# A change to a kernel

A Trainium2 kernel in Tile. Each change is traced through the code before it is run; then its result is given, and at the end why.

## The inputs

From the reference program:

~~~python
D_MODEL = 1024
BATCH = 1
SEQ = 2048
DEPTH = 1
GRID_W = 64
CTX_LEN = 256
D_MIX = D_MODEL
F_WIDTH = D_MIX // 4
N_FGROUPS = 4
FGROUP_DIM = F_WIDTH // N_FGROUPS
SSD_WIDTH = D_MIX - F_WIDTH
SSD_HEAD_DIM = 64
SSD_HEADS = SSD_WIDTH // SSD_HEAD_DIM
SSD_GROUPS = 4
HEADS_PER_GROUP = SSD_HEADS // SSD_GROUPS
D_STATE = 128
BC_WIDTH = SSD_GROUPS * D_STATE
CONV_DIM = SSD_WIDTH + 2 * BC_WIDTH
D_CONV = 7
CHUNK = 128
XBC_OFF = F_WIDTH + SSD_WIDTH
IN_WIDTH = XBC_OFF + CONV_DIM + 2 * SSD_HEADS
D_FF = -(-8 * D_MODEL // (3 * 256)) * 256
N_MOD = 6
EPS = 1e-6
kernel_name = 'fourier_ssd_hybrid_prefix_block'
_drawn_inputs = setup_inputs
def setup_inputs(seed: int = 0) -> dict:
    key = jax.random.key(seed)
    ks = jax.random.split(key, 24)
    nrm = lambda k, shape, fan_in: jax.random.normal(k, shape, jnp.float32) * fan_in ** -0.5
    gain = lambda k, n: 1.0 + 0.05 * jax.random.normal(k, (DEPTH, n), jnp.float32)
    dt0 = jnp.exp(jax.random.uniform(ks[10], (DEPTH, 2, SSD_HEADS), jnp.float32)
                  * (math.log(0.1) - math.log(0.001)) + math.log(0.001))
    return {
        'x': jax.random.normal(ks[0], (BATCH, SEQ, D_MODEL), jnp.float32),
        'c': jax.random.normal(ks[1], (BATCH, D_MODEL), jnp.float32),
        'ctx': jax.random.normal(ks[2], (BATCH, CTX_LEN, D_MODEL), jnp.float32),
        'c_ctx': jax.random.normal(ks[3], (D_MODEL,), jnp.float32),
        'w_ada': nrm(ks[4], (DEPTH, D_MODEL, N_MOD * D_MODEL), D_MODEL),
        'b_ada': 0.01 * jax.random.normal(ks[5], (DEPTH, N_MOD * D_MODEL), jnp.float32),
        'g_pre_mix': gain(ks[6], D_MODEL),
        'g_post_mix': gain(ks[7], D_MODEL),
        'g_pre_ffn': gain(ks[8], D_MODEL),
        'g_post_ffn': gain(ks[9], D_MODEL),
        'w_in': nrm(ks[11], (DEPTH, D_MODEL, IN_WIDTH), D_MODEL),
        'conv_w': nrm(ks[12], (DEPTH, CONV_DIM, D_CONV), D_CONV),
        'conv_b': 0.01 * jax.random.normal(ks[13], (DEPTH, CONV_DIM), jnp.float32),
        'dt_bias': dt0 + jnp.log(-jnp.expm1(-dt0)),
        'a_log': jnp.log(jax.random.uniform(ks[14], (DEPTH, 2, SSD_HEADS), jnp.float32, 1.0, 16.0)),
        'd_skip': 1.0 + 0.1 * jax.random.normal(ks[15], (DEPTH, SSD_HEADS), jnp.float32),
        'g_ssd': gain(ks[16], SSD_WIDTH),
        'w_out': nrm(ks[17], (DEPTH, D_MIX, D_MODEL), D_MIX),
        'w_gate': nrm(ks[18], (DEPTH, D_MODEL, D_FF), D_MODEL),
        'w_up': nrm(ks[19], (DEPTH, D_MODEL, D_FF), D_MODEL),
        'w_down': nrm(ks[20], (DEPTH, D_FF, D_MODEL), D_FF),
    }
def setup_inputs(seed=0):
    import zlib
    import numpy as np
    out = dict(_drawn_inputs(seed))
    spreads = {}
    factors = {'ctx': 5.439, 'c_ctx': 3.494, 'b_ada': 3.351, 'conv_b': 8.0, 'd_skip': 27.769}
    for name, (base, spread) in spreads.items():
        noise = np.random.default_rng([zlib.crc32(name.encode()), seed]).standard_normal(out[name].shape)
        drawn = base * np.exp(spread * noise) if base else spread * noise
        out[name] = __import__('jax').numpy.asarray(drawn.astype(out[name].dtype))
    for name, factor in factors.items():
        out[name] = (out[name] * factor).astype(out[name].dtype)
    return out
~~~

## The kernel

This version passes the check below. Parts that the changes do not touch are left out, as marked.

~~~python
# ... lines 1 to 5 stand in the diff
from concourse import mybir
from concourse._compat import with_exitstack
F32 = mybir.dt.float32
F32R = mybir.dt.float32r
BF16 = mybir.dt.bfloat16
I32 = mybir.dt.int32
AF = mybir.ActivationFunctionType
ALU = mybir.AluOpType
PSUM = bass.MemoryType.PSUM
DRAM = bass.MemoryType.DRAM
P = 128
D = 1024
KD = D // P
SEQ = 2048
CTX = 256
NCH = SEQ // P
HALF = 1024
ROW = 64
UF0, Z0, X0, B0, C0, DT0 = 0, 256, 1024, 1792, 2304, 2816
XB, BB, CB, ZB = 6, 4, 4, 6
NH = 12
HD = 64
NG = 4
HPG = 3
GW = HPG * HD
# ... lines 31 to 43 stand in the diff
    dft1 = np.zeros((2, HD, 2, 2, HD))
    f = np.arange(HD)
    ang = 2 * np.pi * ((f[:, None] * f[None, :]) % HD) / HD
    s = 1.0 / math.sqrt(SEQ * HD)
    for g in range(2):
# ... lines 49 to 55 stand in the diff
    l1 = np.arange(P)[None, None, None, :]
    a2 = 2 * np.pi * ((n1 * (16 * l1 + p + 4 * q)) % SEQ) / SEQ
    k_f = np.stack([np.cos(a2), np.sin(a2)], axis=3).astype(np.float32)
    return {"k_c": np.ascontiguousarray(k_c), "k_f": np.ascontiguousarray(k_f)}
@with_exitstack
def fourier_ssd_block(ctx, tc, a, dbg=None):
    nc = tc.nc
    V, S, G, T = nc.vector, nc.scalar, nc.gpsimd, nc.tensor
    dma = nc.sync.dma_start
    put = nc.scalar.dma_start
    stop_after = (dbg or {}).get("stop")
    x_d = a["x"].rearrange("b t d -> (b t) d")
# ... lines 68 to 70 left out
    w_out = a["w_out"].rearrange("l d c -> (l d) c")
# ... lines 72 to 75 left out
    cp = ctx.enter_context(tc.tile_pool(name="cp", bufs=1))
    dp = ctx.enter_context(tc.tile_pool(name="dp", bufs=1, space=DRAM))
    pm = ctx.enter_context(tc.tile_pool(name="pm", bufs=2, space=PSUM))
    ap = ctx.enter_context(tc.tile_pool(name="ap", bufs=2))
    wp = ctx.enter_context(tc.tile_pool(name="wp", bufs=2))
    gs = ExitStack()
    g_ = gs.enter_context(tc.tile_pool(name="g", bufs=2))
    px = gs.enter_context(tc.tile_pool(name="px", bufs=2, space=PSUM))
    def mm():
        return pm.tile([P, 2, 512], F32, tag="mm", name="mm")
    def pair():
        return px.tile([P, 2, 512], F32, tag="y", name="y", bufs=1)
    def bank():
        return px.tile([P, 512], F32, tag="a", name="a")
    def act(slot, dt=F32R, shape=(P, KD, 512)):
        return ap.tile(list(shape), dt, tag=slot, name="act" + slot)
    def scratch(name, shape):
        return dp.tile(shape, F32, tag=name, name=name)
    def wsplit(src, shape):
        raw = wp.tile(shape, F32, tag="raw", name="raw", bufs=4)
        dma(raw, src)
        hi = wp.tile(shape, F32R, tag="hi", name="hi")
        S.copy(hi, raw)
# ... lines 99 to 128 stand in the diff
        n = len(src)
        ssq = pool.tile([P, 4], F32, tag="ssq", name="ssq")
        xt = []
        for t in range(n):
            xx = pool.tile([P, D], F32, tag=tags[t], name="xt", bufs=4 if tags[t] == "xt" else 2)
            dma(xx, src[t])
            xt.append(xx)
        for t in range(n):
            jk = pool.tile([P, D], BF16, tag="v", name="junk")
            S.activation(jk, xt[t], AF.Square, accum_out=ssq[:, t : t + 1])
        rstd = rsqrt_cols(pool, ssq[:, 0:n], n, 1.0 / D)
        for t in range(n):
            V.tensor_scalar(xt[t], xt[t], rstd[:, t : t + 1], None, ALU.mult)
        return xt
    def modulate_split(pool, xt, hi, lo, scol, shcol, psum):
        n = len(xt)
        w = n * P
        for k in range(KD):
            ps = psum()
            for t in range(n):
                T.transpose(ps[:, t * P : (t + 1) * P], xt[t][:, k * P : (k + 1) * P], ident)
            v = pool.tile([P, 512], F32, tag="v", name="v")
            S.activation(v[:, 0:w], ps[:, 0:w], AF.Identity, bias=shcol[:, k : k + 1], scale=scol[:, k : k + 1])
            V.tensor_copy(hi[:, k, 0:w], v[:, 0:w])
            V.tensor_tensor(lo[:, k, 0:w], v[:, 0:w], hi[:, k, 0:w].bitcast(F32), op=ALU.subtract)
    def section_rows(sec, i=0):
        base = 0 if sec == 2 else sec * HALF + i * 512
        src = ctx_d if sec == 2 else x_d
# ... lines 157 to 161 left out
    pt = bank()
# ... lines 163 to 171 left out
    pt = bank()
# ... lines 173 to 175 left out
    gpre, gssd, convb, bcol = vcol[:, 0:8], vcol[:, 8:14], vcol[:, 14:28], vcol[:, 28:44]
# ... lines 177 to 182 left out
    dsk = cp.tile([P, NH], F32, name="dsk")
# ... lines 184 to 186 left out
    c4 = g_.tile([P, KD, 4], F32R, tag="lh", name="c4", bufs=1)
# ... lines 188 to 190 left out
    xt0 = None
    for kp in range(KD // 2):
# ... lines 193 to 197 left out
        for kk in range(2):
# ... lines 199 to 213 left out
    pt = bank()
# ... lines 215 to 220 left out
    V.tensor_tensor(mlo, mlo, bcol.unsqueeze(2).to_broadcast([P, 16, 2]), op=ALU.add)
# ... lines 222 to 226 left out
    mods_d = [scratch(f"mod{i}", [1, D]) for i in range(4)]
    def ada_steps():
        for i in range(4):
            acc = g_.tile([P, D], F32, tag="adacc", name="adacc", bufs=1)
            for kb in range(KD):
                wa = wp.tile([P, D], F32, tag="raw", name="adaw", bufs=4)
# ... lines 233 to 239 left out
            br = wp.tile([1, D], F32, tag="raw", name="br", bufs=4)
# ... lines 241 to 246 left out
            if i != 1:
                gr = wp.tile([1, D], F32, tag="raw", name="gr", bufs=4)
                dma(gr, a[{0: "g_post_mix", 2: "g_pre_ffn", 3: "g_post_ffn"}[i]])
                if i == 2:
                    V.scalar_tensor_tensor(br, br, 1.0, gr, ALU.add, ALU.mult)
                else:
                    V.tensor_tensor(br, br, gr, op=ALU.mult)
            dma(mods_d[i], br)
# ... lines 255 to 260 stand in the diff
    xtok_d = [scratch(f"xtok{h}", [8 if h < 2 else 2, P, XB * P]) for h in range(3)]
    btok_d = [scratch(f"btok{h}", [8 if h < 2 else 2, P, BB * P]) for h in range(3)]
    bT_d = [scratch(f"bT{h}", [BB, P, HALF]) for h in range(2)]
    cT_d = [scratch(f"cT{h}", [CB, P, HALF]) for h in range(2)]
    szT_d = [scratch(f"szT{h}", [ZB, P, HALF]) for h in range(2)]
    ufT_d = [[scratch(f"ufT{h}{j}", [P, HALF]) for j in range(2)] for h in range(2)]
    fT_d = [scratch(f"fT{j}", [P, SEQ]) for j in range(2)]
    hin_d = [scratch(f"hin{c}", [P, NH * HD]) for c in range(NCH)]
    def project(w, acts):
        hi, lo = w
        ps = mm()
        for i, (xh, xl, n) in enumerate(acts):
            for k in range(KD):
                for j, (wt, xx) in enumerate(((hi, xh), (hi, xl), (lo, xh))):
                    T.matmul(ps[:, i, 0:n], wt[:, k, :], xx[:, k, 0:n],
                             start=k == 0 and j == 0, stop=k == KD - 1 and j == 2)
        return ps.rearrange("p a b -> p (a b)")
    def dt_section(acts, sec):
        nch = 8 if sec < 2 else 2
        c0 = 8 * sec
        n24 = nch * 24
        raw = g_.tile([P, KD, 24], F32, tag="v", name="dtraw")
        dma(raw, w_in[:, :, DT0 : DT0 + 24])
        w48 = g_.tile([P, KD, 48], F32R, tag="lh", name="w48", bufs=1)
        S.copy(w48[:, :, 0:24], raw)
        V.tensor_tensor(w48[:, :, 24:48], raw, w48[:, :, 0:24].bitcast(F32), op=ALU.subtract)
        ps = pair()
        for i, (xh, xl, n) in enumerate(acts):
# ... lines 289 to 293 left out
        sb = g_.tile([48, HALF], F32, tag="tok", name="dt_sb")
        S.copy(sb[:, 0 : nch * P], ps[0:48].rearrange("p a b -> p (a b)")[:, 0 : nch * P])
        dtp = g_.tile([P, 6, 192], F32, tag="dtp", name="dtp", bufs=1)
# ... lines 297 to 300 left out
        def v3(t):
            return t.rearrange("p (c h) -> p c h", h=24)
        pt = bank()
# ... lines 304 to 307 left out
        S.activation(u, u, AF.Sigmoid, scale=-1.0)
        V.tensor_scalar(z, u, -1.0, 2.0, ALU.mult, ALU.add)
        V.reciprocal(z, z)
        V.tensor_tensor(z, u, z, op=ALU.mult)
        V.tensor_tensor(u, z, z, op=ALU.mult)
# ... lines 313 to 321 left out
        V.tensor_tensor(v3(da), v3(dt), b24(aneg), op=ALU.mult)
        yield
        ps = bank()
# ... lines 325 to 327 left out
        T.matmul(ps[:, n24 : 2 * n24], ones, da, start=True, stop=True)
        ac = q
        V.tensor_copy(ac, ps[:, 0:n24])
        V.tensor_tensor(z, ps[:, n24 : 2 * n24], ac, op=ALU.subtract)
        S.activation(z, z, AF.Exp)
        V.tensor_tensor(scs[:, c0 : c0 + nch, :].rearrange("p c h -> p (c h)"), z, dt, op=ALU.mult)
# ... lines 334 to 339 stand in the diff
            yield
            pt = bank()
            at = g_.tile([96, 2, P], F32, tag="v", name="dt_at")
            for i in range(2):
                T.transpose(pt[0:96, i * P : (i + 1) * P], ac[:, i * 96 : (i + 1) * 96], ident)
            V.tensor_copy(at.rearrange("r i q -> r (i q)"), pt[0:96, 0 : 2 * P])
# ... lines 346 to 349 left out
        acc = g_.tile([P, HALF], F32, tag="acc", name="acc")[:, 0:n]
# ... lines 351 to 363 left out
        st = g_.tile([P, HALF], F32, tag="tok", name="tok")[:, 0:n]
# ... lines 365 to 371 left out
    def column_block(kind, j, sec, ps):
# ... lines 373 to 377 left out
        elif kind == "B":
            acc = conv(ps, n, row, XB + j)
            if sec < 2:
                put(bT_d[sec][j], acc)
            return lambda: to_tokens(acc, n, btok_d[sec], j)
        elif kind == "C":
            put(cT_d[sec][j], conv(ps, n, row, XB + BB + j))
        elif kind == "z":
# ... lines 386 to 391 stand in the diff
            put(ufT_d[sec][j], uf)
    off = {"u": UF0, "z": Z0, "x": X0, "B": B0, "C": C0}
    def hb(t, n=HD):
        return t.unsqueeze(2).to_broadcast([P, t.shape[1], n])
    def heads(t):
        return t.rearrange("p (h e) -> p h e", e=HD)
    def weighted(ci, d, xt):
        xd = g_.tile([P, NH * HD], F32, tag="xd", name="xd", bufs=1)
        G.tensor_tensor(heads(xd), heads(xt), hb(scs[:, ci, d * NH : (d + 1) * NH]), op=ALU.mult)
        return xd
    def chunk_state(ci, d, xd, bt, h_prev, h):
        es = slice(d * NH, (d + 1) * NH)
        if h_prev is not None:
            G.tensor_tensor(heads(h), heads(h_prev), hb(hdec[:, ci, es]), op=ALU.mult)
        for hh in range(2):
            ps = bank()
            for gg in range(2):
                g = 2 * hh + gg
                T.matmul(ps[:, gg * GW : (gg + 1) * GW], bt[:, g * P : (g + 1) * P], xd[:, g * GW : (g + 1) * GW],
                         start=True, stop=True)
            hv = h[:, hh * 2 * GW : (hh + 1) * 2 * GW]
            if h_prev is None:
                V.tensor_copy(hv, ps[:, 0 : 2 * GW])
            else:
                V.tensor_tensor(hv, hv, ps[:, 0 : 2 * GW], op=ALU.add)
        return h
    def new_h():
        return g_.tile([P, NH * HD], F32, tag="h", name="h")
    hstate = {"f": None, "b": None}
    hbfin_d = scratch("hbfin", [P, NH * HD])
    def load_tok(c):
        sec, i = (2, c - NCH) if c >= NCH else divmod(c, 8)
        xt = g_.tile([P, NH * HD], F32, tag="l_x", name="l_x")
        dma(xt, xtok_d[sec][i])
        bt = g_.tile([P, BB * P], F32, tag="l_b", name="l_b")
        dma(bt, btok_d[sec][i])
        return xt, bt
# ... lines 429 to 440 left out
            h = g_.tile([P, NH * HD], F32, tag="dtp", name="hc", bufs=1)
# ... lines 442 to 503 left out
                gg = g_.tile([P, 4, 256], F32, tag="acc", name="gg")
# ... lines 505 to 516 left out
    blocks = light[:2]
# ... lines 518 to 522 left out
    def prep_section(sec, i, slot, xt=None, tags=("xt",) * 4):
        s = 1 if sec == 2 else 0
        if xt is None:
            xt = load_norm(g_, section_rows(sec, i), tags)
        hi, lo = act(slot), act(slot)
        modulate_split(g_, xt, hi, lo, scc[:, s, :], shc[:, s, :], bank)
        return hi, lo, len(xt) * P
    ada = ada_steps()
    fnet = iter(())
    wq = {}
    def want(bi):
        if bi < len(blocks) and bi not in wq and blocks[bi][0] != "dt":
# ... lines 535 to 727 stand in the diff
        src = w_down[2 * fp * P : 2 * (fp + 1) * P, n * 512 : (n + 1) * 512]
        return src.rearrange("(f p) c -> p f c", p=P), [P, 2, 512]
    stream = []
    for _ in order:
        stream += [up_src(i, f) for f in range(NF) for i in range(2)]
        stream += [down_src(n, fp) for n in range(2) for fp in range(NF // 2)]
    ready = {}
    pos = [0]
    def fetch(n):
        for i in range(pos[0], min(pos[0] + n, len(stream))):
            if i not in ready:
                ready[i] = wsplit(*stream[i])
    def next_w():
# ... lines 741 to 746 stand in the diff
        rs = rsqrt_cols(p3, ss, 4, 1.0 / D)
        for t in range(4):
            x2 = p3.tile([P, D], F32, tag="xt", name="fx", bufs=4)
            dma(x2, x2_d[4 * b + t])
            V.scalar_tensor_tensor(os_[t], os_[t], rs[:, t : t + 1], gffn, ALU.mult, ALU.mult)
            V.tensor_tensor(os_[t], os_[t], x2, op=ALU.add)
            dma(out_d[(4 * b + t) * P : (4 * b + t + 1) * P, :], os_[t])
    def finish_last(b, os_, sq, acc):
        x2s = []
        for t in range(4):
            x2 = p3.tile([P, D], F32, tag="xt", name="fx", bufs=4)
            dma(x2, x2_d[4 * b + t])
            x2s.append(x2)
        for t in range(4):
            at = acc[t // 2][:, t % 2, :]
            jk = p3.tile([P, 512], BF16, tag="fjk", name="fjk")
            S.activation(jk, at, AF.Square, accum_out=sq[:, t, 1:2])
            ss = p3.tile([P, 1], F32, tag="fss", name="fss")
            V.tensor_tensor(ss, sq[:, t, 0:1], sq[:, t, 1:2], op=ALU.add)
            rs = rsqrt_cols(p3, ss, 1, 1.0 / D)
            for n, src in ((1, at), (0, os_[t][:, 0:512])):
                ot = os_[t][:, n * 512 : (n + 1) * 512]
# ... lines 769 to 781 stand in the diff
            sg = p3.tile([P, 512], F32, tag="sg", name="sg")
            S.activation(sg, ps[:, 0, :], AF.Silu)
            V.tensor_tensor(sg, ps[:, 1, :], sg, op=ALU.mult)
            th, tl_ = hh[f // 8][:, f % 8, :], hl[f // 8][:, f % 8, :]
            S.copy(th, sg)
            V.tensor_tensor(tl_, sg, th.bitcast(F32), op=ALU.subtract)
# ... lines 788 to 790 left out
        sq = p3.tile([P, 4, 2], F32, tag="fsq", name="fsq")
        res = None
        for n in range(2):
# ... lines 794 to 808 left out
            for t in range(4):
                ot = os_[t][:, n * 512 : (n + 1) * 512]
                V.tensor_copy(ot, acc[t // 2][:, t % 2, :])
                jk = p3.tile([P, 512], BF16, tag="fjk", name="fjk")
                S.activation(jk, ot, AF.Square, accum_out=sq[:, t, n : n + 1])
            if n == 0:
# ... lines 815 to 824 stand in the diff
        "conv_w", "conv_b", "dt_bias", "a_log", "d_skip", "g_ssd", "w_out", "w_gate", "w_up", "w_down"]
def kernel(**inputs):
    import concourse.bacc as _bacc
    from concourse.bass_utils import run_bass_kernel_spmd as _run
    nc = _bacc.Bacc("TRN2", target_bir_lowering=False, num_devices=1, dynamic_dma_scratch_size=1024)
    arrays, args = {}, {}
# ... lines 831 to 840 left out
~~~

## The check

Each version is built for the chip and then run in the instruction-level simulator with its race detector on. The run must end, and the outputs must be finite and agree with the reference within bounds. A version can fail by a data race, a semaphore race, a deadlock, NaN or inf, wrong values, a read of memory that it has not written, or a refusal by the build. The simulator fills memory that was never written with NaN and refuses most reads of bytes that still belong to an earlier tile. Tile gives a tile its slot at its first write; tiles of one tag take their slots in the order in which the code first writes them, while other ready work may be reordered; a deadlock over slots is found when the kernel is built. The race detector takes semaphore waits and drains, with what follows from them, as order. Queue order serves between TensorE's matmuls and transposes, except in the row-tile case below; on another engine it does not order a compute instruction's write after an earlier compute instruction's read, whatever the distance. It also counts as data races, when nothing orders them, two engines on one PSUM bank and 32-partition quadrant, reads included; two matmuls from different row tiles of one tiling mode into one bank and quadrant; and two Pool instructions in which different Q7 cores both read or both write the same 16 partitions, the cores being counted from each operand's start partition. A wait on an engine's compute instruction covers its earlier compute instructions. Most reads of SBUF or PSUM bytes last written under another tensor's name are refused, padding included.

## Change 1, to the kernel above

~~~diff
--- before.py
+++ after.py
@@ -1,5 +1,6 @@
 import math
 from contextlib import ExitStack
+from types import SimpleNamespace
 import numpy as np
 import concourse.bass as bass
 import concourse.tile as tile
@@ -31,13 +32,11 @@
 DFF = 2816
 NF = DFF // P
 EPS = 1e-6
-BIG = 3.0e38
 def shape_constants():
     i = np.arange(P)
     le = (i[:, None] <= i[None, :]).astype(np.float32)
     ge = np.ascontiguousarray(le.T)
     ident = np.eye(P, dtype=np.float32)
-    mask = [np.where(m > 0, np.float32(BIG), np.float32(-BIG)).astype(np.float32) for m in (le, ge)]
     fold = np.zeros((P, 24), np.float32)
     fold[:24] = np.eye(24)
     fold[24:48] = np.eye(24)
@@ -49,7 +48,7 @@
         dft1[g, :, 0, g, :] = np.cos(ang) * s
         dft1[g, :, 1, g, :] = -np.sin(ang) * s
     dft1 = dft1.reshape(P, 4 * HD).astype(np.float32)
-    k_c = np.concatenate([ident, le, ge, mask[0], mask[1], fold, dft1], axis=1)
+    k_c = np.concatenate([ident, le, ge, fold, dft1], axis=1)
     n1 = np.arange(P)[:, None, None, None]
     p = np.arange(4)[None, :, None, None]
     q = np.arange(4)[None, None, :, None]
@@ -99,30 +98,41 @@
         lo = wp.tile(shape, F32R, tag="lo", name="lo")
         V.tensor_tensor(lo, raw, hi.bitcast(F32), op=ALU.subtract)
         return hi, lo
-    def rsqrt_cols(pool, ssq, n, scale):
+    def rsqrt_steps(pool, ssq, n, scale, out):
         ms = pool.tile([P, n], F32, tag="rq_ms", name="rq_ms")
         V.tensor_scalar(ms, ssq, scale, EPS, ALU.mult, ALU.add)
+        yield
         ih = pool.tile([P, n], I32, tag="rq_ih", name="rq_ih")
         V.tensor_scalar(ih, ms.bitcast(I32), 1, None, ALU.logical_shift_right)
+        yield
         yi = pool.tile([P, n], I32, tag="rq_yi", name="rq_yi")
         V.tensor_scalar(yi, ih, -1, 0x5F3759DF, ALU.mult, ALU.add)
+        yield
         V.tensor_scalar(ms, ms, -0.5, None, ALU.mult)
+        yield
         y = yi.bitcast(F32)
         for it in range(3):
             t = pool.tile([P, n], F32, tag="rq_t", name="rq_t")
             V.tensor_tensor(t, y, y, op=ALU.mult)
+            yield
             V.tensor_tensor(t, t, ms, op=ALU.mult)
-            yn = pool.tile([P, n], F32, tag="rq_y", name="rq_y")
+            yield
+            yn = pool.tile([P, n], F32, tag="rq_y", name="rq_y", bufs=6)
             V.scalar_tensor_tensor(yn, t, 1.5, y, ALU.add, ALU.mult)
             y = yn
-        return y
-    kc = cp.tile([P, 5 * P + 24 + 256], F32, name="kc")
+            yield
+        out.append(y)
+    def rsqrt_cols(pool, ssq, n, scale):
+        out = []
+        for _ in rsqrt_steps(pool, ssq, n, scale, out):
+            pass
+        return out[0]
+    kc = cp.tile([P, 3 * P + 24 + 256], F32, name="kc")
     nc.scalar.dma_start(kc, a["k_c"])
     ident = kc[:, 0:P]
     tri = (kc[:, P : 2 * P], kc[:, 2 * P : 3 * P])
-    mask = kc[:, 3 * P : 5 * P].rearrange("p (d q) -> p d q", d=2)
-    fold = kc[0:48, 5 * P : 5 * P + 24]
-    dft1 = kc[:, 5 * P + 24 :]
+    fold = kc[0:48, 3 * P : 3 * P + 24]
+    dft1 = kc[:, 3 * P + 24 :]
     ones = cp.tile([P, P], F32, name="ones")
     V.memset(ones, 1.0)
     def load_norm(pool, src, tags=("xt",) * 4):
@@ -255,6 +265,7 @@
             yield
     lda = cp.tile([P, NCH, 24], F32, name="lda")
     eacs = cp.tile([P, NCH, 24], F32, name="eacs")
+    dtb1 = cp.tile([P, NCH, NH], F32, name="dtb1")
     scs = cp.tile([P, NCH + 2, 24], F32, name="scs")
     hdec = cp.tile([P, NCH + 2, 24], F32, name="hdec")
     acs_d = [scratch(f"acsd{h}", [8 * 24, P]) for h in range(2)]
@@ -334,6 +345,7 @@
         S.activation(hdec[:, c0 : c0 + nch, :].rearrange("p c h -> p (c h)"), ps[:, n24 : 2 * n24], AF.Exp)
         if sec < 2:
             S.activation(eacs[:, c0 : c0 + nch, :].rearrange("p c h -> p (c h)"), ac, AF.Exp)
+            V.tensor_copy(dtb1[:, c0 : c0 + nch, :], v3(dt)[:, :, NH:])
             V.tensor_scalar(u, dt, 1.2e-38, None, ALU.max)
             S.activation(u, u, AF.Ln)
             V.tensor_tensor(lda[:, c0 : c0 + nch, :].rearrange("p c h -> p (c h)"), u, ac, op=ALU.subtract)
@@ -386,6 +398,7 @@
             sz = g_.tile([P, HALF], F32, tag="tok", name="sz")
             S.activation(sz, ps, AF.Silu)
             put(szT_d[sec][j], sz)
+            last_sz[:] = [sz]
         elif kind == "u":
             uf = g_.tile([P, HALF], F32, tag="tok", name="uf")
             S.copy(uf, ps)
@@ -535,193 +548,7 @@
             kind, j, sec = blocks[bi]
             c0 = off[kind] + j * P
             wq[bi] = wsplit(w_in[:, :, c0 : c0 + P], [P, KD, P])
-    scans, dts, late = [], [], None
-    want(0)
-    want(1)
-    acts = {0: [prep_section(0, 0, "A", xt0)]}
-    acts[0].append(prep_section(0, 1, "B", None, ("u", "u", "acc", "acc")))
-    acts[2] = [prep_section(2, 0, "C", None, ("tok", "tok"))]
-    for bi, (kind, j, sec) in enumerate(blocks):
-        for l in range(3):
-            want(bi + l)
-        if kind == "C" and sec == 0 and j == 0:
-            acts[1] = [prep_section(1, 0, "C")]
-        if kind == "dt":
-            if sec == 1:
-                acts[1].append(prep_section(1, 1, "A"))
-            dts.append(dt_section(acts[sec], sec))
-            next(dts[-1])
-            continue
-        ps = project(wq.pop(bi), acts[sec])
-        if late:
-            late()
-        late = column_block(kind, j, sec, ps)
-        if dts and next(dts[0], 0) == 0:
-            dts.pop(0)
-        if bi > 1:
-            next(ada, None)
-        next(fnet, None)
-        if kind == "u" and j == 1 and sec == 1:
-            fnet = fourier_steps()
-        if kind == "x" and j == XB - 1:
-            scans.append((bi + 1, scan_steps(sec)))
-        if scans and scans[0][0] < bi and next(scans[0][1], 0) == 0:
-            scans.pop(0)
-    for it in [ada, fnet] + [f for _, f in scans]:
-        for _ in it:
-            pass
-    x2_d = [scratch(f"x2{c}", [P, D]) for c in range(NCH)]
-    mcol = cp.tile([P, 16], F32, name="mcol")
-    wo = [[act(slot) for _ in range(2)] for slot in ("B", "A")]
-    wo_hi, wo_lo = [w[0] for w in wo], [w[1] for w in wo]
-    gmix = g_.tile([P, D], F32, tag="dtp", name="gmix", bufs=1)
-    dma(gmix, mods_d[0].rearrange("a d -> (a d)").partition_broadcast(P))
-    h_b = new_h()
-    dma(h_b, hbfin_d)
-    hs = {"b": h_b}
-    def chunk_a(c):
-        s, i = divmod(c, 8)
-        cs = slice(i * P, (i + 1) * P)
-        xt, bt = load_tok(c)
-        hf = g_.tile([P, NH * HD], F32, tag="lh", name="l_h", bufs=1)
-        dma(hf, hin_d[c])
-        bT = g_.tile([P, BB, P], F32, tag="v", name="l_bT")
-        dma(bT, bT_d[s].rearrange("g n q -> n g q")[:, :, cs])
-        cT = g_.tile([P, CB, P], F32, tag="l_cT", name="l_cT")
-        dma(cT, cT_d[s].rearrange("g n q -> n g q")[:, :, cs])
-        sz = g_.tile([P, ZB, P], F32, tag="tok", name="l_sz")
-        dma(sz, szT_d[s].rearrange("j f q -> f j q")[:, :, cs])
-        off = g_.tile([P, D], F32, tag="u", name="off")
-        fch = off[:, NH * HD :].rearrange("p (j q) -> p j q", j=2)
-        off = off[:, 0 : NH * HD]
-        for j in range(2):
-            dma(fch[:, j, :], fT_d[j][:, c * P : (c + 1) * P])
-        xr = wp.tile([P, D], F32, tag="raw", name="xr", bufs=4)
-        dma(xr, x_d[c * P : (c + 1) * P, :])
-        ps = bank()
-        for g in range(NG):
-            T.matmul(ps[:, g * P : (g + 1) * P], bT[:, g, :], cT[:, g, :], start=True, stop=True)
-        sc = g_.tile([P, NG, P], F32, tag="sc", name="sc")
-        S.copy(sc.rearrange("p g q -> p (g q)"), ps)
-        offb = g_.tile([P, NH * HD], F32, tag="adacc", name="offb", bufs=1)
-        for d, h, t in ((0, hf, off), (1, hs["b"], offb)):
-            for hh in range(2):
-                ps = bank()
-                for gg in range(2):
-                    g = 2 * hh + gg
-                    T.matmul(ps[:, gg * GW : (gg + 1) * GW], cT[:, g, :], h[:, g * GW : (g + 1) * GW],
-                             start=True, stop=True)
-                e0 = d * NH + hh * 6
-                V.tensor_tensor(heads(t[:, hh * 2 * GW : (hh + 1) * 2 * GW]), heads(ps[:, 0 : 2 * GW]),
-                                hb(eacs[:, c, e0 : e0 + 6]), op=ALU.mult)
-        G.tensor_tensor(off, off, offb, op=ALU.add)
-        G.tensor_tensor(heads(offb), heads(xt), hb(dsk), op=ALU.mult)
-        G.tensor_tensor(off, off, offb, op=ALU.add)
-        if c > 0:
-            hs["b"] = chunk_state(c, 1, weighted(c, 1, xt), bt, hs["b"], new_h())
-        return xt, sc, off, sz, fch, xr
-    def chunk_b(c, xt, sc, off, sz, fch, xr):
-        s, i = divmod(c, 8)
-        yT = pair().rearrange("p a b -> p (a b)")
-        for j in range(XB):
-            T.matmul(yT[:, j * P : (j + 1) * P], off[:, j * P : (j + 1) * P], ident, start=j % 4 == 0, stop=False)
-        av = acs_d[s][i * 24 : (i + 1) * 24].rearrange("(d h) q -> d h q", d=2)
-        for g in range(NG):
-            ab = g_.tile([P, 2, HPG, P], F32, tag="xt", name="ab", bufs=4)
-            for d in range(2):
-                dma(ab[:, d], av[d, g * HPG : (g + 1) * HPG].partition_broadcast(P))
-            V.tensor_tensor(ab, ab, mask.unsqueeze(2).to_broadcast([P, 2, HPG, P]), op=ALU.min)
-            for d in range(2):
-                for r in range(HPG):
-                    e = d * NH + g * HPG + r
-                    S.activation(ab[:, d, r, :], ab[:, d, r, :], AF.Exp, bias=lda[:, c, e : e + 1])
-            w = ab[:, 0]
-            V.tensor_tensor(w, w, ab[:, 1], op=ALU.add)
-            V.tensor_tensor(w, w, sc[:, g, :].unsqueeze(1).to_broadcast([P, HPG, P]), op=ALU.mult)
-            for r in range(HPG):
-                h = g * HPG + r
-                T.matmul(yT[(h % 2) * HD : (h % 2 + 1) * HD, (h // 2) * P : (h // 2 + 1) * P],
-                         xt[:, h * HD : (h + 1) * HD], w[:, r, :], start=False, stop=h in (6, 7, NH - 2, NH - 1))
-        yg = g_.tile([P, ZB, P], F32, tag="acc", name="yg")
-        V.tensor_tensor(yg.rearrange("p j q -> p (j q)"), yT[:, 0 : ZB * P], sz.rearrange("p j q -> p (j q)"), op=ALU.mult)
-        yh = wp.tile([P, KD, P], F32R, tag="hi", name="yh")
-        yl = wp.tile([P, KD, P], F32R, tag="lo", name="yl")
-        S.copy(yh[:, 2:, :], yg)
-        V.tensor_tensor(yl[:, 2:, :], yg, yh[:, 2:, :].bitcast(F32), op=ALU.subtract)
-        S.copy(yh[:, 0:2, :], fch)
-        V.tensor_tensor(yl[:, 0:2, :], fch, yh[:, 0:2, :].bitcast(F32), op=ALU.subtract)
-        sq = off.rearrange("p (j q) -> p j q", j=ZB)
-        S.activation(sq, yg, AF.Square)
-        V.tensor_tensor(sq[:, 0:3], sq[:, 0:3], sq[:, 3:6], op=ALU.add)
-        V.tensor_tensor(sq[:, 0], sq[:, 0], sq[:, 1], op=ALU.add)
-        sm = sq[:, 0]
-        V.tensor_tensor(sm, sq[:, 0], sq[:, 2], op=ALU.add)
-        return yh, yl, sm, xr
-    def out_mm(ps, yh, yl, ks):
-        for n in range(2):
-            for k in ks:
-                for j, (a_, w_) in enumerate(((yh, wo_hi[n]), (yl, wo_hi[n]), (yh, wo_lo[n]))):
-                    T.matmul(ps[:, n, :], a_[:, k, :], w_[:, k, :], start=k == ks[0] and j == 0,
-                             stop=k == ks[-1] and j == 2)
-        return ps.rearrange("p a b -> p (a b)")
-    def chunk_c(c, yh, yl, sm, xr):
-        pf = out_mm(mm(), yh, yl, (0, 1))
-        o = wp.tile([P, D], F32, tag="raw", name="o", bufs=4)
-        S.copy(o, pf)
-        ps = bank()
-        T.matmul(ps[:, 0:1], sm, ones[:, 0:1], start=True, stop=True)
-        rs = rsqrt_cols(g_, ps[:, 0:1], 1, 1.0 / (NH * HD))
-        pyo = out_mm(mm(), yh, yl, range(2, KD))
-        V.scalar_tensor_tensor(o, pyo, rs, o, ALU.mult, ALU.add)
-        jk = g_.tile([P, D], BF16, tag="v", name="jk")
-        sq = g_.tile([P, 1], F32, tag="sq1", name="sq1")
-        S.activation(jk, o, AF.Square, accum_out=sq)
-        rs = rsqrt_cols(g_, sq, 1, 1.0 / D)
-        V.scalar_tensor_tensor(o, o, rs, gmix, ALU.mult, ALU.mult)
-        V.tensor_tensor(xr, xr, o, op=ALU.add)
-        dma(x2_d[c], xr)
-    pend = chunk_a(NCH - 1)
-    for n in range(2):
-        for kp in range(KD // 2):
-            raw = wp.tile([P, 2, 512], F32, tag="raw", name="wo", bufs=4)
-            dma(raw, w_out[2 * kp * P : 2 * (kp + 1) * P, n * 512 : (n + 1) * 512].rearrange("(k p) c -> p k c", p=P))
-            for kk in range(2):
-                k = 2 * kp + kk
-                g = ones[:, 0:1] if k < 2 else gssd[:, k - 2 : k - 1]
-                S.activation(wo_hi[n][:, k, :], raw[:, kk, :], AF.Copy, scale=g)
-                V.scalar_tensor_tensor(wo_lo[n][:, k, :], raw[:, kk, :], g, wo_hi[n][:, k, :].bitcast(F32),
-                                       ALU.mult, ALU.subtract)
-    for c in range(NCH - 1, -1, -1):
-        cur = pend
-        if c > 0:
-            pend = chunk_a(c - 1)
-        chunk_c(c, *chunk_b(c, *cur))
-    if stop_after == 2:
-        for c in range(NCH):
-            dma(a["x2"][c], x2_d[c])
-        gs.close()
-        return
-    mr = g_.tile([16, P], F32, tag="v", name="mr")
-    dma(mr[0:8, :], mods_d[1].rearrange("a (k p) -> (a k) p", p=P))
-    dma(mr[8:16, :], mods_d[2].rearrange("a (k p) -> (a k) p", p=P))
-    pt = bank()
-    T.transpose(pt[:, 0:16], mr, ident[0:16, 0:16])
-    V.tensor_copy(mcol, pt[:, 0:16])
-    def ffn_prep(pool, b, psum):
-        xt = load_norm(pool, [x2_d[4 * b + t] for t in range(4)])
-        hi, lo = act("C"), act("C")
-        modulate_split(pool, xt, hi, lo, mcol[:, 8:16], mcol[:, 0:8], psum)
-        return hi, lo
     order = [3, 2, 1, 0]
-    cur = ffn_prep(g_, order[0], bank)
-    gs.close()
-    p3s = ExitStack()
-    p3 = p3s.enter_context(tc.tile_pool(name="p3", bufs=2, reuse_waits="tile"))
-    pac = p3s.enter_context(tc.tile_pool(name="pac", bufs=2, space=PSUM, reuse_waits="tile"))
-    def fmm(which):
-        return (pm if which == 0 else pac).tile([P, 2, 512], F32, tag="mm", name="fmm")
-    gffn = p3.tile([P, D], F32, name="gffn", bufs=1)
-    dma(gffn, mods_d[3].rearrange("a d -> (a d)").partition_broadcast(P))
     def up_src(i, f):
         return (w_gate, w_up)[i][:, :, f * P : (f + 1) * P], [P, KD, P]
     def down_src(n, fp):
@@ -741,6 +568,395 @@
         fetch(2)
         pos[0] += 1
         return ready.pop(pos[0] - 1)
+    x2_d = [scratch(f"x2{c}", [P, D]) for c in range(NCH)]
+    mcol = cp.tile([P, 16], F32, name="mcol")
+    wo_hi, wo_lo, hs = [], [], {}
+    ordered = {mybir.EngineType.PE, mybir.EngineType.DVE, mybir.EngineType.Activation, mybir.EngineType.Pool}
+    def steps(gen, n=99):
+        for _ in range(n):
+            if next(gen, 0) == 0:
+                return
+    def chunk_loads(c):
+        ch = SimpleNamespace(c=c)
+        s, i = divmod(c, 8)
+        cs = slice(i * P, (i + 1) * P)
+        ch.xt, ch.bt = load_tok(c)
+        ch.hf = g_.tile([P, NH * HD], F32, tag="lh", name="l_h", bufs=1)
+        dma(ch.hf, hin_d[c])
+        ch.bT = g_.tile([P, BB, P], F32, tag="v", name="l_bT")
+        dma(ch.bT, bT_d[s].rearrange("g n q -> n g q")[:, :, cs])
+        ch.cT = g_.tile([P, CB, P], F32, tag="l_cT", name="l_cT")
+        dma(ch.cT, cT_d[s].rearrange("g n q -> n g q")[:, :, cs])
+        off = g_.tile([P, D], F32, tag="u", name="off")
+        ch.off = off[:, 0 : NH * HD]
+        ch.fch = off[:, NH * HD :].rearrange("p (j q) -> p j q", j=2)
+        for j in range(2):
+            dma(ch.fch[:, j, :], fT_d[j][:, c * P : (c + 1) * P])
+        return ch
+    def gate_load(ch):
+        s, i = divmod(ch.c, 8)
+        src = szT_d[s].rearrange("j f q -> f j q")[:, :, i * P : (i + 1) * P]
+        ch.sz = g_.tile([P, ZB, P], F32, tag="tok", name="l_sz")
+        if last_sz:
+            dma(ch.sz[:, 0 : ZB - 1, :], src[:, 0 : ZB - 1, :])
+            S.copy(ch.sz[:, ZB - 1, :], last_sz.pop()[:, i * P : (i + 1) * P])
+        else:
+            dma(ch.sz, src)
+    def decay_loads(ch):
+        s, i = divmod(ch.c, 8)
+        av = acs_d[s][i * 24 : (i + 1) * 24].rearrange("(d h) q -> d h q", d=2)
+        ch.ab = []
+        for g in range(NG):
+            ab = g_.tile([P, 2, HPG, P], F32, tag="xt", name="ab", bufs=4)
+            for d in range(2):
+                dma(ab[:, d], av[d, g * HPG : (g + 1) * HPG].partition_broadcast(P))
+            ch.ab.append(ab)
+    def fourier_split(ch):
+        ch.yh = wp.tile([P, KD, P], F32R, tag="hi", name="yh")
+        ch.yl = wp.tile([P, KD, P], F32R, tag="lo", name="yl")
+        S.copy(ch.yh[:, 0:2, :], ch.fch)
+        G.tensor_tensor(ch.yl[:, 0:2, :], ch.fch, ch.yh[:, 0:2, :].bitcast(F32), op=ALU.subtract)
+    def state_prep(ch):
+        ch.h = hs["b"]
+        if ch.c > 0:
+            ch.xd = weighted(ch.c, 1, ch.xt)
+            hs["b"] = new_h()
+            G.tensor_tensor(heads(hs["b"]), heads(ch.h), hb(hdec[:, ch.c, NH:]), op=ALU.mult)
+    def scores(ch):
+        ps = bank()
+        for g in range(NG):
+            T.matmul(ps[:, g * P : (g + 1) * P], ch.bT[:, g, :], ch.cT[:, g, :], start=True, stop=True)
+        ch.sc = g_.tile([P, NG, P], F32, tag="sc", name="sc")
+        S.copy(ch.sc.rearrange("p g q -> p (g q)"), ps)
+        ch.dg = g_.tile([P, NG, P], F32, tag="v", name="dg")
+        G.tensor_tensor(ch.dg, ch.sc, ident.unsqueeze(1).to_broadcast([P, NG, P]), op=ALU.mult)
+    def state_terms(ch):
+        ch.offb = g_.tile([P, NH * HD], F32, tag="adacc", name="offb", bufs=1)
+        for d, h, t in ((0, ch.hf, ch.off), (1, ch.h, ch.offb)):
+            for hh in range(2):
+                ps = bank()
+                for gg in range(2):
+                    g = 2 * hh + gg
+                    T.matmul(ps[:, gg * GW : (gg + 1) * GW], ch.cT[:, g, :], h[:, g * GW : (g + 1) * GW],
+                             start=True, stop=True)
+                e0 = d * NH + hh * 6
+                V.tensor_tensor(heads(t[:, hh * 2 * GW : (hh + 1) * 2 * GW]), heads(ps[:, 0 : 2 * GW]),
+                                hb(eacs[:, ch.c, e0 : e0 + 6]), op=ALU.mult)
+                yield
+        if ch.c > 0:
+            for hh in range(2):
+                ps = bank()
+                for gg in range(2):
+                    g = 2 * hh + gg
+                    T.matmul(ps[:, gg * GW : (gg + 1) * GW], ch.bt[:, g * P : (g + 1) * P],
+                             ch.xd[:, g * GW : (g + 1) * GW], start=True, stop=True)
+                hv = hs["b"][:, hh * 2 * GW : (hh + 1) * 2 * GW]
+                V.tensor_tensor(hv, hv, ps[:, 0 : 2 * GW], op=ALU.add)
+                yield
+    def skip_terms(ch):
+        ds = g_.tile([P, NG], F32, tag="ds", name="ds")
+        V.reduce_sum(ds, ch.dg, axis=mybir.AxisListType.X)
+        dq = g_.tile([P, NH], F32, tag="dq", name="dq")
+        V.tensor_tensor(dq.rearrange("p (g r) -> p g r", r=HPG), dtb1[:, ch.c, :].rearrange("p (g r) -> p g r", r=HPG),
+                        ds.unsqueeze(2).to_broadcast([P, NG, HPG]), op=ALU.mult)
+        V.tensor_tensor(dq, dq, dsk, op=ALU.add)
+        yield
+        G.tensor_tensor(ch.off, ch.off, ch.offb, op=ALU.add)
+        G.tensor_tensor(heads(ch.offb), heads(ch.xt), hb(dq), op=ALU.mult)
+        G.tensor_tensor(ch.off, ch.off, ch.offb, op=ALU.add)
+    def decay_shift(ch, g):
+        for d in range(2):
+            for r in range(HPG):
+                e = d * NH + g * HPG + r
+                S.activation(ch.ab[g][:, d, r, :], ch.ab[g][:, d, r, :], AF.Identity, bias=lda[:, ch.c, e : e + 1])
+    def decay_pick(ch, g):
+        w = ch.ab[g][:, 1]
+        V.copy_predicated(w, tri[0].bitcast(I32).unsqueeze(1).to_broadcast([P, HPG, P]), ch.ab[g][:, 0])
+        S.activation(w, w, AF.Exp)
+    def decay_scores(ch, g):
+        w = ch.ab[g][:, 1]
+        V.tensor_tensor(w, w, ch.sc[:, g, :].unsqueeze(1).to_broadcast([P, HPG, P]), op=ALU.mult)
+    def weights(ch):
+        decay_shift(ch, 0)
+        yield
+        for g in range(NG):
+            if g + 1 < NG:
+                decay_shift(ch, g + 1)
+            decay_pick(ch, g)
+            yield
+            if g > 0:
+                decay_scores(ch, g - 1)
+                yield
+        decay_scores(ch, NG - 1)
+        yield
+    def outputs_mm(ch):
+        ch.yT = pair().rearrange("p a b -> p (a b)")
+        for j in range(XB):
+            T.matmul(ch.yT[:, j * P : (j + 1) * P], ch.off[:, j * P : (j + 1) * P], ident, start=j % 4 == 0, stop=False)
+        for h in range(NH):
+            T.matmul(ch.yT[(h % 2) * HD : (h % 2 + 1) * HD, (h // 2) * P : (h // 2 + 1) * P],
+                     ch.xt[:, h * HD : (h + 1) * HD], ch.ab[h // HPG][:, 1, h % HPG, :],
+                     start=False, stop=h in (6, 7, NH - 2, NH - 1))
+    def gate(ch):
+        ch.yg = g_.tile([P, ZB, P], F32, tag="acc", name="yg")
+        V.tensor_tensor(ch.yg.rearrange("p j q -> p (j q)"), ch.yT[:, 0 : ZB * P],
+                        ch.sz.rearrange("p j q -> p (j q)"), op=ALU.mult)
+        S.copy(ch.yh[:, 2:, :], ch.yg)
+    def gate_split(ch):
+        V.tensor_tensor(ch.yl[:, 2:, :], ch.yg, ch.yh[:, 2:, :].bitcast(F32), op=ALU.subtract)
+        ch.sq = ch.off.rearrange("p (j q) -> p j q", j=ZB)
+        S.activation(ch.sq, ch.yg, AF.Square)
+    def square_sums(ch):
+        sq = ch.sq
+        V.tensor_tensor(sq[:, 0:3], sq[:, 0:3], sq[:, 3:6], op=ALU.add)
+        V.tensor_tensor(sq[:, 0], sq[:, 0], sq[:, 1], op=ALU.add)
+        V.tensor_tensor(sq[:, 0], sq[:, 0], sq[:, 2], op=ALU.add)
+    def out_mm(ps, ch, ks, n):
+        for k in ks:
+            for j, (a_, w_) in enumerate(((ch.yh, wo_hi[n]), (ch.yl, wo_hi[n]), (ch.yh, wo_lo[n]))):
+                T.matmul(ps[:, n, :], a_[:, k, :], w_[:, k, :], start=k == ks[0] and j == 0,
+                         stop=k == ks[-1] and j == 2)
+    def fourier_mm(ch):
+        ch.pf = mm()
+        for n in range(2):
+            out_mm(ch.pf, ch, (0, 1), n)
+    def fourier_out(ch):
+        ch.o = wp.tile([P, D], F32, tag="raw", name="o", bufs=4)
+        S.copy(ch.o, ch.pf.rearrange("p a b -> p (a b)"))
+    def group_norm(ch):
+        ps = bank()
+        T.matmul(ps[:, 0:1], ch.sq[:, 0], ones[:, 0:1], start=True, stop=True)
+        ch.r1 = []
+        return rsqrt_steps(g_, ps[:, 0:1], 1, 1.0 / (NH * HD), ch.r1)
+    def mix_out(ch):
+        V.scalar_tensor_tensor(ch.o, ch.py.rearrange("p a b -> p (a b)"), ch.r1[0], ch.o, ALU.mult, ALU.add)
+        jk = g_.tile([P, D], BF16, tag="v", name="jk")
+        sq = g_.tile([P, 1], F32, tag="sq1", name="sq1")
+        S.activation(jk, ch.o, AF.Square, accum_out=sq)
+        ch.r2 = []
+        return rsqrt_steps(g_, sq, 1, 1.0 / D, ch.r2)
+    def mix_scale(ch):
+        V.scalar_tensor_tensor(ch.o, ch.o, ch.r2[0], hs["gmix"], ALU.mult, ALU.mult)
+    def residual(ch):
+        V.tensor_tensor(ch.xr, ch.xr, ch.o, op=ALU.add)
+        dma(x2_d[ch.c], ch.xr)
+    def tile_norm(t):
+        xn = g_.tile([P, D], F32, tag="acc", name="xn")
+        dma(xn, x2_d[NCH - 4 + t])
+        sq = g_.tile([P, 1], F32, tag="sq2", name="sq2")
+        jk = f_hi[:, :, t * P : (t + 1) * P]
+        S.activation(jk, xn.rearrange("p (k q) -> p k q", k=KD), AF.Square, accum_out=sq)
+        yield
+        rs = []
+        for _ in rsqrt_steps(g_, sq, 1, 1.0 / D, rs):
+            yield
+        V.tensor_scalar(xn, xn, rs[0], None, ALU.mult)
+        prep["xn"] = xn
+    def tile_modulate(xn):
+        for kk in range(0, KD, 4):
+            ps = bank()
+            v = xn[:, kk * P : (kk + 4) * P].rearrange("p (k q) -> p k q", k=4)
+            for k in range(4):
+                T.transpose(ps[:, k * P : (k + 1) * P], xn[:, (kk + k) * P : (kk + k + 1) * P], ident)
+            for k in range(4):
+                S.activation(v[:, k, :], ps[:, k * P : (k + 1) * P], AF.Identity,
+                             bias=mcol[:, kk + k : kk + k + 1], scale=mcol[:, 8 + kk + k : 9 + kk + k])
+    def tile_split(xn, t):
+        ts = slice(t * P, (t + 1) * P)
+        for kk in range(0, KD, 4):
+            v = xn[:, kk * P : (kk + 4) * P].rearrange("p (k q) -> p k q", k=4)
+            V.tensor_copy(f_hi[:, kk : kk + 4, ts], v)
+            V.tensor_tensor(f_lo[:, kk : kk + 4, ts], v, f_hi[:, kk : kk + 4, ts].bitcast(F32), op=ALU.subtract)
+    def first_product(xs, res):
+        fetch(1)
+        ps = mm()
+        whi, wlo = ready[0]
+        for half in range(2):
+            for k in range(4 * half, 4 * half + 4):
+                for j, (wt, xx) in enumerate(((whi, xs[0]), (whi, xs[1]), (wlo, xs[0]))):
+                    T.matmul(ps[:, 0, :], wt[:, k, :], xx[:, k, :], start=k == 0 and j == 0, stop=k == KD - 1 and j == 2)
+            yield
+        res.append(ps)
+    idle = iter(())
+    prep = {}
+    last_sz = []
+    def chunk_front(ch):
+        fourier_split(ch)
+        state_prep(ch)
+        scores(ch)
+        steps(state_terms(ch))
+        steps(skip_terms(ch))
+    def chunk_step(c, ch, nx, pv, ppv):
+        if nx:
+            state_prep(nx)
+        outputs_mm(ch)
+        if nx:
+            decay_loads(nx)
+            gate_load(nx)
+        r2 = mix_out(pv) if pv else idle
+        if ppv:
+            mix_scale(ppv)
+        w = st = sk = idle
+        xn, tn = prep.pop("xn", None), prep.pop("tn", idle)
+        if nx:
+            scores(nx)
+            w, st, sk = weights(nx), state_terms(nx), skip_terms(nx)
+        steps(r2, 2)
+        gate(ch)
+        if ppv:
+            residual(ppv)
+        gate_split(ch)
+        fourier_mm(ch)
+        if c == 0:
+            next(first)
+        steps(w, 1)
+        fourier_out(ch)
+        steps(sk, 1)
+        steps(r2, 2)
+        for _ in range(4):
+            steps(st, 1)
+            steps(r2, 1)
+            steps(tn, 1)
+        steps(sk)
+        for _ in range(2):
+            steps(w, 1)
+            steps(st, 1)
+        square_sums(ch)
+        ch.py = mm()
+        out_mm(ch.py, ch, range(2, KD), 0)
+        if pv:
+            pv.xr = wp.tile([P, D], F32, tag="raw", name="xr", bufs=4)
+            dma(pv.xr, x_d[pv.c * P : (pv.c + 1) * P, :])
+        r1 = group_norm(ch)
+        steps(w, 1)
+        steps(r2, 2)
+        steps(w, 1)
+        for _ in range(6):
+            steps(r1, 2)
+            steps(w, 1)
+            steps(r2, 1)
+            steps(tn, 1)
+        steps(r1)
+        steps(r2)
+        steps(tn)
+        if nx:
+            fourier_split(nx)
+        if xn is not None:
+            tile_modulate(xn)
+            tile_split(xn, 3 - c // 2)
+        if c in (9, 7, 5, 3):
+            prep["tn"] = tile_norm((9 - c) // 2)
+            next(prep["tn"])
+        out_mm(ch.py, ch, range(2, KD), 1)
+    def load_wo(n, slot):
+        wo_hi.append(act(slot))
+        wo_lo.append(act(slot))
+        for kp in range(KD // 2):
+            raw = wp.tile([P, 2, 512], F32, tag="raw", name="wo", bufs=4)
+            dma(raw, w_out[2 * kp * P : 2 * (kp + 1) * P, n * 512 : (n + 1) * 512].rearrange("(k p) c -> p k c", p=P))
+            for kk in range(2):
+                k = 2 * kp + kk
+                g = ones[:, 0:1] if k < 2 else gssd[:, k - 2 : k - 1]
+                S.activation(wo_hi[n][:, k, :], raw[:, kk, :], AF.Copy, scale=g)
+                V.scalar_tensor_tensor(wo_lo[n][:, k, :], raw[:, kk, :], g, wo_hi[n][:, k, :].bitcast(F32),
+                                       ALU.mult, ALU.subtract)
+    def begin_outputs():
+        hs["b"] = new_h()
+        dma(hs["b"], hbfin_d)
+        hs["gmix"] = g_.tile([P, D], F32, tag="dtp", name="gmix", bufs=1)
+        dma(hs["gmix"], mods_d[0].rearrange("a d -> (a d)").partition_broadcast(P))
+        mr = g_.tile([16, P], F32, tag="v", name="mr")
+        dma(mr[0:8, :], mods_d[1].rearrange("a (k p) -> (a k) p", p=P))
+        dma(mr[8:16, :], mods_d[2].rearrange("a (k p) -> (a k) p", p=P))
+        pt = bank()
+        T.transpose(pt[:, 0:16], mr, ident[0:16, 0:16])
+        V.tensor_copy(mcol, pt[:, 0:16])
+    pend = []
+    scans, dts, late = [], [], None
+    want(0)
+    want(1)
+    acts = {0: [prep_section(0, 0, "A", xt0)]}
+    acts[0].append(prep_section(0, 1, "B", None, ("u", "u", "acc", "acc")))
+    acts[2] = [prep_section(2, 0, "C", None, ("tok", "tok"))]
+    for bi, (kind, j, sec) in enumerate(blocks):
+        for l in range(3):
+            want(bi + l)
+        if kind == "C" and sec == 0 and j == 0:
+            acts[1] = [prep_section(1, 0, "C")]
+        if kind == "dt":
+            if sec == 1:
+                acts[1].append(prep_section(1, 1, "A"))
+            dts.append(dt_section(acts[sec], sec))
+            next(dts[-1])
+            continue
+        if bi == len(blocks) - 2:
+            for it in [ada, fnet] + [f for _, f in scans]:
+                for _ in it:
+                    pass
+            begin_outputs()
+            pend.append(chunk_loads(NCH - 1))
+            chunk_front(pend[0])
+        if bi == len(blocks) - 1:
+            load_wo(0, "B")
+            decay_loads(pend[0])
+            steps(weights(pend[0]))
+        ps = project(wq.pop(bi), acts[sec])
+        if late:
+            late()
+        late = column_block(kind, j, sec, ps)
+        if dts and next(dts[0], 0) == 0:
+            dts.pop(0)
+        if bi > 1:
+            next(ada, None)
+        next(fnet, None)
+        if kind == "u" and j == 1 and sec == 1:
+            fnet = fourier_steps()
+        if kind == "x" and j == XB - 1:
+            scans.append((bi + 1, scan_steps(sec)))
+        if scans and scans[0][0] < bi and next(scans[0][1], 0) == 0:
+            scans.pop(0)
+    load_wo(1, "C")
+    f_hi, f_lo = act("A"), act("A")
+    ps0 = []
+    first = first_product((f_hi, f_lo), ps0)
+    ch, pv, ppv = pend[0], None, None
+    gate_load(ch)
+    nx = chunk_loads(NCH - 2)
+    with tc.manual_schedule(engines=ordered):
+        for c in range(NCH - 1, -1, -1):
+            chunk_step(c, ch, nx, pv, ppv)
+            if c == 1:
+                fetch(1)
+            ppv, pv, ch, nx = pv, ch, nx, chunk_loads(c - 2) if c > 1 else None
+        steps(first)
+        fetch(2)
+        pv.xr = wp.tile([P, D], F32, tag="raw", name="xr", bufs=4)
+        dma(pv.xr, x_d[pv.c * P : (pv.c + 1) * P, :])
+        r2 = mix_out(pv)
+        mix_scale(ppv)
+        residual(ppv)
+        steps(r2)
+        mix_scale(pv)
+        residual(pv)
+    if stop_after == 2:
+        for c in range(NCH):
+            dma(a["x2"][c], x2_d[c])
+        gs.close()
+        return
+    def ffn_prep(pool, b, psum):
+        xt = load_norm(pool, [x2_d[4 * b + t] for t in range(4)])
+        hi, lo = act("A"), act("A")
+        modulate_split(pool, xt, hi, lo, mcol[:, 8:16], mcol[:, 0:8], psum)
+        return hi, lo
+    cur = f_hi, f_lo
+    gs.close()
+    p3s = ExitStack()
+    p3 = p3s.enter_context(tc.tile_pool(name="p3", bufs=2, reuse_waits="tile"))
+    pac = p3s.enter_context(tc.tile_pool(name="pac", bufs=2, space=PSUM, reuse_waits="tile"))
+    def fmm(which):
+        return (pm if which == 0 else pac).tile([P, 2, 512], F32, tag="mm", name="fmm")
+    gffn = p3.tile([P, D], F32, name="gffn", bufs=1)
+    dma(gffn, mods_d[3].rearrange("a d -> (a d)").partition_broadcast(P))
     def finish(b, os_, sq):
         ss = p3.tile([P, 4], F32, tag="fss", name="fss")
         V.tensor_tensor(ss, sq[:, :, 0], sq[:, :, 1], op=ALU.add)
@@ -769,13 +985,16 @@
                 V.scalar_tensor_tensor(ot, src, rs, gffn[:, n * 512 : (n + 1) * 512], ALU.mult, ALU.mult)
                 V.tensor_tensor(ot, ot, x2s[t][:, n * 512 : (n + 1) * 512], op=ALU.add)
             dma(out_d[(4 * b + t) * P : (4 * b + t + 1) * P, :], os_[t])
-    def ffn(b, xh, xl, gu, nxt, prev, last):
-        hh = [act("B"), act("B"), act("A")]
-        hl = [act("A")] + [p3.tile([P, KD, 512], F32R, tag="actx", name="actx") for _ in range(2)]
+    def ffn(b, xh, xl, gu, nxt, prev, last, begun=None):
+        hh = [act("B"), act("B"), act("C")]
+        hl = [act("C")] + [p3.tile([P, KD, 512], F32R, tag="actx", name="actx") for _ in range(2)]
         for f in range(NF):
-            ps = fmm(gu)
+            ps = begun or fmm(gu)
             for i in range(2):
                 whi, wlo = next_w()
+                if begun:
+                    begun = None
+                    continue
                 for k in range(KD):
                     for j, (wt, xx) in enumerate(((whi, xh), (whi, xl), (wlo, xh))):
                         T.matmul(ps[:, i, :], wt[:, k, :], xx[:, k, :], start=k == 0 and j == 0, stop=k == KD - 1 and j == 2)
@@ -815,10 +1034,9 @@
                 res = nxt()
         return res, lambda: finish(b, os_, sq)
     gu, prev = 0, None
-    fetch(2)
     for n, b in enumerate(order):
         nxt = (lambda: ffn_prep(p3, order[n + 1], lambda: fmm(1 - gu)[:, 0, :])) if n < 3 else (lambda: None)
-        cur, prev = ffn(b, *cur, gu, nxt, prev, n == 3)
+        cur, prev = ffn(b, *cur, gu, nxt, prev, n == 3, ps0.pop() if n == 0 else None)
         gu = 1 - gu
     p3s.close()
 _INS = ["x", "c", "ctx", "c_ctx", "w_ada", "b_ada", "g_pre_mix", "g_post_mix", "g_pre_ffn", "g_post_ffn", "w_in",
~~~

### Trace

1. Hunks in the diff's order:
 - Import of `SimpleNamespace`. `BIG` and the two masks leave `k_c`; `kc` narrows to 3P+24+256.
 - `rsqrt_cols` becomes a wrapper of the generator `rsqrt_steps` (tags `rq_ms`, `rq_ih`, `rq_yi`, `rq_t`, and `rq_y` with `bufs=6`).
 - New constant tile `dtb1` and its write in `dt_section`.
 - `last_sz` keeps the last `sz` tile.
 - The chunk phase is cut into small functions, run by `chunk_step` inside `tc.manual_schedule(engines=ordered)`. Chunk 15's front moves before the last two blocks. Slots: `wo` in B and C, the first FFN input in A.
 - `ffn` takes `begun`; `hh`/`hl` use C in place of A.

2. Constants: the concatenation gives ident, le, ge, fold, dft1, which is 3·128+24+256 columns. `fold` starts at 3P and `dft1` at 3P+24. Both match.

3. Is the new decay mathematics the same? Before, `min` with ±BIG masks sent the wrong triangle to exp(-BIG)=0, and the two directions were summed. Now `copy_predicated` puts direction 0 where `tri[0]` (le) is nonzero and leaves direction 1 elsewhere. The diagonal belonged to both directions, so direction 1's diagonal term is missing. There the exponent is ln(dt)−acs+acs = ln(dt), so the term is dt·score(diagonal)·x. `skip_terms` adds `dtb1 * ds`, where `ds` sums scores times `ident`. The sum runs over the free axis and picks sc[p,g,p]. The values agree.

4. PSUM: `pm` holds 2×2 banks, `px` 1×2+2×1, 8 in all. At c=0 `pf`, then the first product, then `py` want `mm` slots. `fourier_out` reads `pf` before `py` is first written, so two slots do. No Pool line names a PSUM operand: `scores` reads `ch.sc`, which is in SBUF.

5. Next-section input: `tile_norm` starts at the end of c=9,7,5,3 for t=0,1,2,3 and reads x2 of chunks 12..15. Chunk 12 is stored by `residual(ppv)` at c=10. `tile_split(xn, 3 - c // 2)` at c=7,5,3,1 gives t=0,1,2,3. `f_hi` is therefore full before the first product at c=0.

6. Weight slots `hi`/`lo`, two each: `yh` of c and of c−1 are live at the end of a step. `fetch(1)` after c=1 takes the slot of `yh`(1), and `fetch(2)` takes that of `yh`(0) after its last product. `raw`, four slots: `o` of pv and ch, `xr`, and one more. These fit.

7. `tok`, two slots: the last `sz` plus `l_sz`(15). The copy from `last_sz` takes columns 896:1024, chunk 15's. That the last block is z with j=5 in section 1 stands in left-out lines. So does the completion of the section 1 `dt_section` before chunk 15's front.

8. `acc`, two slots: `yg`(9), `xn`(t=0), then `yg`(8) in `yg`(9)'s freed slot, then `yg`(7) likewise. `xn`(t=1) is written after `tile_split` at c=7. Slots come from a free pool, so this closes.

9. Do the interleaved rsqrt generators fit their slots? All three (r1, r2, tn) draw from `g_`, whose default is `bufs=2`. Only `rq_y` has 6. Number the operations of one generator: 1 writes `ms`; 2 makes `ih`; 3 makes `yi`; 4 halves `ms`; then 5,6,7 / 8,9,10 / 11,12,13 are t, t·ms, yn. `ms` is last read by operation 12. `t` lives over 5–7, 8–10 and 11–13.

10. Take c=15: pv is None, so r2 is `idle`, and tn is idle. Only r1 runs, one `ms`. Take c=14: r2 belongs to chunk 15. It has run 2+2+4+2 = 10 operations before the six-trip loop, and r1 then writes a second `ms`. Two slots suffice.

11. Take c=8. `prep.pop("tn")` returns the generator begun at c=9, stopped after its Square. r2 = `mix_out(pv)` for chunk 9. Before the six-trip loop:
 - r2: `steps(r2, 2)`, `steps(r2, 2)`, four singles, `steps(r2, 2)` = 10 operations. Its `ms` is still needed by operation 12.
 - tn: `for _ in range(4)` with `steps(tn, 1)` = 4 operations. Its `ms` is needed by its own operation 12.
 Both `rq_ms` slots are therefore held.

12. The loop's first trip is `steps(r1, 2)`, whose operation 1 is `ms = pool.tile(... tag="rq_ms")` with `V.tensor_scalar(ms, ssq, ...)`. It is the first write of a third live `rq_ms` tile. r2's operation 12 comes in the second trip, after this write, and tn's later still. All are Vector instructions, and `ordered` contains `mybir.EngineType.DVE`. Under code order on the Vector queue, r1's write waits for a slot that only a later instruction of the same queue can free.

13. Is a slot perhaps free because a generator has ended? `steps` stops early only when `next(gen, 0) == 0`. The yields give None, so each call really advances one operation, and neither generator is near its 13th. The counts stand.

14. Is `rq_t` affected as well? First trip: r2's 11 takes a `t`, tn's 5 takes a `t`. Second trip: r2's 12, tn's 6. Third trip starts with r1's operation 5, a third `t`, while r2's 13 and tn's 7 are still ahead. It is the same circular wait a second time. `rq_yi` does not clash: r2's is released after its operation 7. `rq_y` has 6.

15. Could reordering save it? Outside the block the scheduler may take other ready work first. Inside, the engine list fixes Vector order by its evident meaning. A looser reading would let r2 and tn run ahead.

16. FFN: `begun` skips the first i=0 product but still consumes `next_w`, and then becomes None. i=1 goes to bank 1 of the same tile. B and C are free after the last `out_mm`, and A feeds `ffn_prep`.

17. Weighing: values, banks and the other slots hold as far as the printed lines go. The triple liveness of `rq_ms` at c=8 with two slots, in a fixed Vector order, is a cycle met while slots are assigned at build, before any simulation. The forecast is a slot deadlock. The doubt rests on how strict the manual order is.

Verdict before the run: it deadlocks (chance of passing: 22 in 100).

### Result

The version deadlocked.

~~~text
DeadlockException: Deadlock detected!
Tile l_x_7933 (needed by I-7934, InstDMACopy from kernel.py::438) is waiting for a slot of tag 'l_x' (without tag= or offset=, a tile's tag is its name) of pool 'g' (bufs=2); all of that tag's slots are held by l_x_7390, l_x_7660.
Tile rq_ms_7590 (needed by I-7591, InstTensorScalarPtr from kernel.py::103) is waiting for a slot of tag 'rq_ms' (without tag= or offset=, a tile's tag is its name) of pool 'g' (bufs=2); all of that tag's slots are held by rq_ms_7454, rq_ms_7501.
Tile l_h_7937 (needed by I-7938, InstDMACopy from kernel.py::585) is waiting for a slot of tag 'lh' of pool 'g' (bufs=1); all of that tag's slots are held by l_h_7664.
Tile off_7943 (needed by I-7944, InstDMACopy from kernel.py::594) is waiting for a slot of tag 'u' of pool 'g' (bufs=2); all of that tag's slots are held by off_7400, off_7670.
Tile l_sz_7981 (needed by I-7982, InstDMACopy from kernel.py::604) is waiting for a slot of tag 'tok' of pool 'g' (bufs=2); all of that tag's slots are held by l_sz_7438, l_sz_7708.
Tile l_b_8205 (needed by I-8206, InstDMACopy from kernel.py::440) is waiting for a slot of tag 'l_b' (without tag= or offset=, a tile's tag is its name) of pool 'g' (bufs=2); all of that tag's slots are held by l_b_7662, l_b_7935.
Tile l_cT_8211 (needed by I-8212, InstDMACopy from kernel.py::589) is waiting for a slot of tag 'l_cT' (without tag= or offset=, a tile's tag is its name) of pool 'g' (bufs=2); all of that tag's slots are held by l_cT_7668, l_cT_7941.
Tile ab_7699 (needed by I-7700, InstDMACopy from kernel.py::612) is waiting for a slot of tag 'xt' of pool 'g' (bufs=4); all of that tag's slots are held by ab_7429, ab_7432, ab_7435, ab_7696.
If the tiles on a line above must be live at the same time, raise bufs= for their tag or give some of them another tag.
  line 1055, in kernel: with tile.TileContext(nc) as tc:
~~~

## Trying a fix

Steps 11 and 12 found it: at c=8 `rq_ms_7454` is chunk 9's r2 tile, `rq_ms_7501` the `tn` tile, and `rq_ms_7590` is r1's first write at line 103. The other lines of the message likely follow from it. Step 14's third `rq_t` needs the same cure: three slots for each tag.

~~~diff
--- before.py
+++ after.py
@@ -100,5 +100,5 @@
         return hi, lo
     def rsqrt_steps(pool, ssq, n, scale, out):
-        ms = pool.tile([P, n], F32, tag="rq_ms", name="rq_ms")
+        ms = pool.tile([P, n], F32, tag="rq_ms", name="rq_ms", bufs=3)
         V.tensor_scalar(ms, ssq, scale, EPS, ALU.mult, ALU.add)
         yield
@@ -113,5 +113,5 @@
         y = yi.bitcast(F32)
         for it in range(3):
-            t = pool.tile([P, n], F32, tag="rq_t", name="rq_t")
+            t = pool.tile([P, n], F32, tag="rq_t", name="rq_t", bufs=3)
             V.tensor_tensor(t, y, y, op=ALU.mult)
             yield
~~~

At most r1, r2 and `tn` are alive together, and each holds one `rq_ms` and one `rq_t`, so three slots close both waits. `rq_ih` needs one slot there, `rq_yi` two, `rq_y` at most six. The price is two tiny slots in `g` and two in `p3`, whose free space rests on left-out lines. The code after c=8, with the first product at c=0 and the changed FFN, has not been scheduled yet; by count its `raw`, `hi` and `mm` slots fit. Chance of passing: 84 in 100.

The patched version passed the check.

The run confirms that the build no longer deadlocks and that the outputs pass in the simulator; the patched version was not run on a chip. The patch cures the fault for the check. It keeps all of the interleaving and gives up only one more small slot for each of two tags, in `g_` and in `p3`. The `rq_t` hunk rests on step 14's count, since no run tested either hunk alone.

## Why change 1 failed

The rule, as the message puts it, is that tiles live at the same time each need a slot of their tag. In a fixed order of one engine, a first write cannot wait for a slot that a later instruction of that engine frees. That `manual_schedule(engines=ordered)` fixes the Vector order is inferred from its use.

Before the change `rsqrt_cols` issued each chain whole, so the last reads of one chain's temporaries came before the next chain's first write in the code. Two slots were then enough.

On a chip. The build stops while the instructions are being ordered, so no program exists and nothing reaches a chip.

The trace in hindsight. Steps 11 and 12 decided it, and both of their counts hold on a recount. The message gives no operation counts. Step 13 is loose where it says that neither generator is near its 13th operation: r2 stands three short of it, but its operation 12 is still ahead, which is what matters.

Step 14's second shortage, on `rq_t`, follows by count but was never reached by a run.

Step 15's doubt, whether Vector might run r2 and `tn` ahead, is settled for this case: it did not. Step 7 rested on left-out lines for the last block and the section 1 `dt_section`. The passing run bears out the outcome of steps 3, 4, 6, 8 and 16 for the patched version, in the simulator.

To carry over. When a helper with temporary tiles becomes a generator and several copies are interleaved under a fixed engine order, count for each tag the tiles between first write and last read or write at every new first write, and compare with `bufs`.
